# A change to a kernel

A Trainium2 kernel in Tile. Each change is traced through the code before it is run; then its result is given, and at the end why.

## The inputs

From the reference program:

~~~python
D_MODEL = 1024
BATCH = 1
SEQ = 512
DEPTH = 1
CHUNK = 64
HGRN_WIDTH = D_MODEL // 2
CONV_WIDTH = D_MODEL - HGRN_WIDTH
HGRN_EXPAND = 128
HGRN_HEADS = HGRN_WIDTH // HGRN_EXPAND
HGRN_HEAD_V = HGRN_WIDTH // HGRN_HEADS
CONV_KERNEL = 31
IN_COLS = 4 * HGRN_WIDTH + 2 * CONV_WIDTH
N_EXPERTS = 16
N_EXPERT_GROUPS = 4
EXPERTS_PER_GROUP = N_EXPERTS // N_EXPERT_GROUPS
TOP_K = 2
D_EXPERT = D_MODEL // 2
ALPHA = (2 * DEPTH) ** 0.25
BETA = (8 * DEPTH) ** -0.25
EPS = 1e-5
kernel_name = "hybrid_hgrn2_conformer_conv_grouped_moe_deepnorm"
_first_inputs = setup_inputs
_narrow_inputs = setup_inputs
~~~

The reference program's inputs, by name, type and shape:

~~~text
x: float32 [1, 512, 1024]
c: float32 [1, 1024]
ada_w: float32 [1, 1024, 6144]
ada_b: float32 [1, 6144]
w_in: float32 [1, 1024, 3072]
b_in: float32 [1, 3072]
hgrn_lb: float32 [1, 512]
hgrn_norm_w: float32 [1, 128]
conv_w: float32 [1, 31, 512]
conv_b: float32 [1, 512]
conv_ln_g: float32 [1, 512]
conv_ln_b: float32 [1, 512]
w_out: float32 [1, 1024, 1024]
b_out: float32 [1, 1024]
ln1_g: float32 [1, 1024]
ln1_b: float32 [1, 1024]
router_w: float32 [1024, 16]
router_bias: float32 [16]
w_gate: float32 [1, 16, 1024, 512]
w_up: float32 [1, 16, 1024, 512]
w_down: float32 [1, 16, 512, 1024]
ln2_g: float32 [1, 1024]
ln2_b: float32 [1, 1024]
~~~

## The kernel

This version passes the check below. Parts that the changes do not touch are left out, as marked.

~~~python
import math
from contextlib import ExitStack
from types import SimpleNamespace
import concourse.bass as bass
import concourse.tile as tile
from concourse import mybir
F32 = mybir.dt.float32
F32R = mybir.dt.float32r
F16 = mybir.dt.float16
BF16 = mybir.dt.bfloat16
I32 = mybir.dt.int32
AF = mybir.ActivationFunctionType
OP = mybir.AluOpType
AX = mybir.AxisListType
ET = mybir.EngineType
PSUM = bass.MemoryType.PSUM
# ... lines 17 to 20 left out
ALPHA = 2.0 ** 0.25
EPS = 1e-5
def bcast_rows(ap, n, parts=128):
    return bass.AP(tensor=ap.tensor, offset=ap.offset, ap=[[0, parts], [1, n]])
def router(nc, tc, K, work, psum, lg_ps):
    v, g, s = nc.vector, nc.gpsimd, nc.scalar
    sg = work.tile([128, 4, 16], F32, name="sg")
    for t in range(4):
        s.activation(sg[:, t, :], lg_ps[t], AF.Sigmoid)
    sb = work.tile([128, 4, 4, 4], F32, name="sb")
    sb16 = sb.rearrange("p t g e -> p t (g e)")
    v.tensor_tensor(sb16, sg, K.rbias[:, None, :].to_broadcast([128, 4, 16]), op=OP.add)
# ... lines 33 to 36 left out
    for d in (1, 2, 3):
        n = 4 - d
        v.tensor_tensor(cmp[:, :, :n], sbm[:, :, d:], sbm[:, :, :n], op=OP.is_gt)
        v.tensor_tensor(rank[:, :, :n], rank[:, :, :n], cmp[:, :, :n], op=OP.add)
        v.tensor_tensor(rank[:, :, d:], rank[:, :, d:], cmp[:, :, :n], op=OP.subtract)
# ... lines 42 to 46 left out
    v.tensor_reduce(gs.rearrange("p t g -> p (t g)"), tmp, axis=AX.X, op=OP.add)
    gm = work.tile([128, 4], F32, name="gm")
    v.tensor_reduce(gm, gs, axis=AX.X, op=OP.max)
    eq = work.tile([128, 4, 4], F32, name="eq")
    v.tensor_tensor(eq, gs, gm[:, :, None].to_broadcast([128, 4, 4]), op=OP.is_equal)
    v.tensor_tensor(eq, eq, K.gcode[:, None, :].to_broadcast([128, 4, 4]), op=OP.mult)
    v.tensor_reduce(gm, eq, axis=AX.X, op=OP.max)
    v.tensor_tensor(eq, eq, gm[:, :, None].to_broadcast([128, 4, 4]), op=OP.is_equal)
    v.tensor_tensor(sel, sel, eq.rearrange("p t g -> p (t g)")[:, :, None].to_broadcast([128, 16, 4]), op=OP.mult)
# ... lines 56 to 62 left out
    v.tensor_tensor(code, sel3, K.eidx[:, None, :].to_broadcast([128, 4, 16]), op=OP.mult)
    hi = work.tile([128, 4], F32, name="hi")
    v.tensor_reduce(hi, code, axis=AX.X, op=OP.max)
    sel1 = work.tile([128, 4, 16], F32, name="sel1")
    v.tensor_tensor(sel1, code, hi[:, :, None].to_broadcast([128, 4, 16]), op=OP.is_equal)
# ... lines 68 to 70 left out
    v.tensor_reduce(ws[:, 0, :], wv, axis=AX.X, op=OP.add)
    v.tensor_tensor(wv, sel1, sg, op=OP.mult)
    v.tensor_reduce(ws[:, 1, :], wv, axis=AX.X, op=OP.add)
# ... lines 74 to 76 left out
    v.tensor_tensor(ws[:, 0, :], ws[:, 0, :], ws[:, 1, :], op=OP.subtract)
# ... lines 78 to 86 left out
    v.tensor_tensor(K.cnt, cnt, K.ebase, op=OP.subtract)
    pos = work.tile([128, 4, 16], F32, name="pos")
    v.tensor_tensor(pos, car, pc[:, 0, :].rearrange("p (t e) -> p t e", t=4), op=OP.add)
    slot = work.tile([128, 2, 4], F32, name="slot")
    ps_ = work.tile([128, 4, 16], F32, name="ps_")
    v.tensor_tensor(ps_, sel3, pos, op=OP.mult)
    v.tensor_reduce(slot[:, 0, :], ps_, axis=AX.X, op=OP.add)
    v.tensor_tensor(ps_, sel1, pos, op=OP.mult)
    v.tensor_reduce(slot[:, 1, :], ps_, axis=AX.X, op=OP.add)
    v.tensor_tensor(slot[:, 0, :], slot[:, 0, :], slot[:, 1, :], op=OP.subtract)
    v.tensor_copy(K.slot, slot)
    for n, iot, dst, nc_ in ((32, K.iota32, K.dst32, 256), (64, K.iota64, K.dst64, 128)):
        parts = 128 // n
        loi = work.tile([128, 2, 4], I32, name="loi", bufs=2)
        lo = work.tile([128, 2, 4], F32, name="lo", bufs=2)
        col = work.tile([128, 2, 4], F32, name="col", bufs=2)
        v.tensor_scalar(loi, K.slot, n - 1, None, op0=OP.bitwise_and)
        v.tensor_copy(lo, loi)
        v.tensor_tensor(col, slot, lo, op=OP.subtract)
        pi = psum.tile([128, nc_], F32, name="pi")
        i = 0
        for k in range(2):
            for t in range(4):
                oh = work.tile([128, 128], F16, name="oh", bufs=3)
                v.tensor_scalar(oh, iot, lo[:, k, t:t + 1], None, op0=OP.is_equal)
                rh = work.tile([128, nc_], F16, name=f"rh{n}", bufs=3)
                v.tensor_scalar(rh, K.iotac[:, 0:256:n // 32], col[:, k, t:t + 1], K.tokc[:, k, t:t + 1],
                                op0=OP.is_equal, op1=OP.mult)
                nc.tensor.matmul(pi, oh, rh, start=i == 0, stop=i == 7)
                i += 1
        tc_ = parts / 4.0
        pad = work.tile([128, nc_], F32, name=f"pad{n}")
        v.tensor_scalar(pad, pi, 0.0, K.pad32 if n == 32 else K.pad64, op0=OP.is_equal, op1=OP.mult)
        if n == 32:
            v.scalar_tensor_tensor(dst, pi, K.qm4, pad, op0=OP.add, op1=OP.add)
            v.tensor_scalar(K.idx, dst, 2047, None, op0=OP.bitwise_and)
        else:
            half = work.tile([128, nc_], F32, name="half")
            v.tensor_scalar(half, pi, 0.5, K.hm2, op0=OP.mult, op1=OP.add)
            v.tensor_tensor(dst, half, pad, op=OP.add)
def moe_consts(nc, K, C, W):
    v, g = nc.vector, nc.gpsimd
    io = W.tile([128, 256], I32, name="io")
    g.iota(io[:, :128], pattern=[[1, 128]], base=0, channel_multiplier=-1)
    K.ident = C.tile([128, 128], F32, name="ident")
    v.tensor_scalar(K.ident, io[:, :128], 0.0, None, op0=OP.is_equal)
    K.tri = C.tile([128, 128], BF16, name="tri")
    v.tensor_scalar(K.tri, io[:, :128], 0.0, None, op0=OP.is_gt)
    K.onesb = C.tile([128, 128], BF16, name="onesb")
# ... lines 136 to 151 stand in the diff
    K.tokc = C.tile([128, 2, 4], F32, name="tokc")
    v.tensor_copy(K.tokc, io4)
    io5 = W.tile([128, 1], I32, name="io5")
    g.iota(io5, pattern=[[0, 1]], base=0, channel_multiplier=1)
    K.qm4 = C.tile([128, 1], F32, name="qm4")
    K.hm2 = C.tile([128, 1], F32, name="hm2")
    K.pad32 = C.tile([128, 1], F32, name="pad32")
    K.pad64 = C.tile([128, 1], F32, name="pad64")
    for q in range(4):
        v.memset(K.qm4[32 * q:32 * q + 32], float(q - 4))
        v.memset(K.hm2[32 * q:32 * q + 32], float(q // 2 - 2))
    v.tensor_copy(K.pad32, io5)
    v.tensor_copy(K.pad64, io5)
    v.tensor_scalar(K.pad32, K.pad32, K.qm4, 4096.0, op0=OP.subtract, op1=OP.add)
    v.tensor_scalar(K.pad64, K.pad64, K.hm2, 2048.0, op0=OP.subtract, op1=OP.add)
    K.gcode = C.tile([128, 4], F32, name="gcode")
    K.rank0 = C.tile([128, 16, 4], F32, name="rank0")
    K.eidx = C.tile([128, 16], F32, name="eidx")
    K.ebase = C.tile([128, 16], F32, name="ebase")
# ... lines 171 to 176 left out
    K.rbias = C.tile([128, 16], F32, name="rbias")
    K.wk = C.tile([128, 2, 4], F32, name="wk")
    K.slot = C.tile([128, 2, 4], I32, name="slot_i")
    K.cnt = C.tile([128, 16], I32, name="cnt_i")
    K.rexp = C.tile([128, 4], F32, name="rexp")
    v.memset(K.rexp, -0.5)
def moe_tables(K, C):
    K.idx = C.tile([128, 256], I32, name="idx_i")
    K.dst32 = C.tile([128, 256], I32, name="dst32")
    K.dst64 = C.tile([128, 128], I32, name="dst64")
    K.g2q = C.tile([128, 256], F32, name="g2q")
    K.g2h = C.tile([128, 512], F32, name="g2h")
def moe_loads(nc, K, wp, w_gate, w_up, w_down):
    def load(e):
        gu, dn = [], []
        for k in range(8):
# ... lines 193 to 195 left out
            gu.append(w)
        for f in range(4):
            w = wp.tile([128, 1024], F32, name="wt")
            nc.sync.dma_start(w, w_down[e, f * 128:(f + 1) * 128, :])
            dn.append(w)
        return gu, dn
    return load
def moe(nc, tc, K, work, psum, wload, wpre, u2d, ysd):
    v, g, s, pe = nc.vector, nc.gpsimd, nc.scalar, nc.tensor
    u2q = u2d.rearrange("t (q c) -> (t q) c", q=4)
    W = dict(wpre)
    XE = [work.tile([128, 256], F32, name=f"xe{i}", bufs=1) for i in range(4)]
    HB = [work.tile([128, 256], F32, name=f"hb{i}", bufs=1) for i in range(4)]
    def gather(e, b):
        xg = work.tile([128, 256], F32, name="xg", bufs=6) if b < 2 else XE[b % 4]
        c = e * 16 + b
        g.indirect_dma_start(out=xg, out_offset=None, in_=u2q,
                             in_offset=bass.IndirectOffsetOnAxis(ap=K.idx[:, c:c + 1], axis=0))
        return xg
    def gu(e, b, xgs, hb):
# ... lines 216 to 219 left out
        pt = psum.tile([128, 2, 4, m], F32, name="pt", bufs=2)
        for i, xg in enumerate(xgs):
            for c in range(2):
                pe.transpose(pt[:, c, :, 32 * i:32 * i + 32], xg[:, c * 128:(c + 1) * 128], K.ident)
        xT = work.tile([128, 2, 4, m], F32, name="xT", bufs=2)
        v.tensor_copy(xT, pt)
        pg = psum.tile([128, 2, cw], F32, name="pg", bufs=2)
        wgu = W[e][0]
# ... lines 228 to 232 left out
        sl = work.tile([128, cw], F32, name="sl", bufs=2)
        s.activation(sl, pg[:, 0, :], AF.Silu)
        h = HB[hb][:, :cw]
        v.tensor_tensor(h, pg[:, 1, :], sl, op=OP.mult)
        return e, b, n, hb
    def dn(e, b, n, hb):
# ... lines 239 to 242 left out
        ph = psum.tile([128, n, 128], F32, name="ph", bufs=2)
        for c in range(n):
            pe.transpose(ph[:, c, :], h[:, c * 128:(c + 1) * 128], K.ident)
        hT = work.tile([128, n, 128], F32, name="hT", bufs=2)
        v.tensor_copy(hT, ph)
        dw = 1024 // nt
        po = psum.tile([128, dw], F32, name="po", bufs=2)
        wd = W[e][1]
        for f in range(4):
            j, c = divmod(f, n)
            for q in range(nt):
                pe.matmul(po[m * q:m * q + m, :], hT[:, c, j * m:j * m + m], wd[f][:, dw * q:dw * q + dw],
                          start=f == 0, stop=f == 3)
        o = work.tile([128, dw], F32, name="o", bufs=2)
        v.tensor_tensor(o, po, K.g2q if n == 1 else K.g2h, op=OP.mult)
        dst, c = (K.dst32, e * 16 + b) if n == 1 else (K.dst64, e * 8 + b // 2)
        g.indirect_dma_start(out=ysd.rearrange("r (q c) -> (r q) c", c=dw),
                             out_offset=bass.IndirectOffsetOnAxis(ap=dst[:, c:c + 1], axis=0), in_=o, in_offset=None)
    engines = (ET.PE, ET.Activation, ET.DVE, ET.Pool)
    def extras(e, first, second):
        n_e = nc.values_load(K.cnt[0:1, e:e + 1], engines=engines, min_val=0, max_val=512)
        def level(b, prev, xgs):
            hb = next(i for i in (0, 1) if i != prev[3])
# ... lines 266 to 287 left out
    for e in range(NE):
        if e + 2 < NE:
            if e + 2 not in W:
                W[e + 2] = wload(e + 2)
# ... lines 292 to 295 left out
def layer_stats(nc, K, work, z, n, tag):
    v = nc.vector
    st = work.tile([128, n // 512, 6], F32, name=tag + "st", bufs=2)
    for i in range(n // 512):
        v.bn_stats(st[:, i, :], z[:, i * 512:(i + 1) * 512])
    mv = work.tile([128, 3], F32, name=tag + "mv", bufs=2)
    v.bn_aggr(mv[:, 0:2], st.rearrange("p a b -> p (a b)"))
    v.tensor_scalar(mv[:, 1:2], mv[:, 1:2], EPS, None, op0=OP.add)
    nc.gpsimd.tensor_tensor(mv[:, 2:3], mv[:, 1:2], K.rexp[:, 0:1], op=OP.pow)
    return mv[:, 0:1], mv[:, 2:3]
def tail(nc, tc, K, work, ysd, out):
    v, g = nc.vector, nc.gpsimd
    rows = []
    for k in range(2):
        for t in range(4):
            r = work.tile([128, 1024], F32, name=f"r{k}", bufs=2)
            nc.sync.dma_start(r, ysd[k * 512 + t * 128:k * 512 + (t + 1) * 128, :])
            rows.append(r)
    for t in range(4):
        z = K.x1a[:, t, :]
        v.scalar_tensor_tensor(z, rows[t], K.wk[:, 0, t:t + 1], z, op0=OP.mult, op1=OP.add)
    for t in range(4):
        z = K.x1a[:, t, :]
        v.scalar_tensor_tensor(z, rows[4 + t], K.wk[:, 1, t:t + 1], z, op0=OP.mult, op1=OP.add)
        mean, rstd = layer_stats(nc, K, work, z, 1024, "f")
        y = work.tile([128, 1024], F32, name="yo", bufs=2)
        v.scalar_tensor_tensor(y, z, mean, K.ln2g, op0=OP.subtract, op1=OP.mult)
        v.scalar_tensor_tensor(y, y, rstd, K.ln2b, op0=OP.mult, op1=OP.add)
        nc.sync.dma_start(out[t * 128:(t + 1) * 128, :], y)
NCH = 8
# ... lines 326 to 334 stand in the diff
    rows = W.tile([128, 128], F32, name="rows")
    v.memset(rows, 0.0)
    names = [("b_in", 24), ("conv_b", 4), ("conv_ln_g", 4), ("conv_ln_b", 4), ("c", 8)]
    r = 0
    K.c0 = {}
    for nm, n in names:
        nc.gpsimd.dma_start(rows[r:r + n, :], I[nm].rearrange("o (r c) -> (o r) c", c=128))
        K.c0[nm] = r
        r += n
    pt = psum.tile([128, 512], F32, name="ms", bufs=4)
    nc.tensor.transpose(pt[:, :128], rows, K.ident)
    K.cols = C.tile([128, 64], F32, name="cols")
    v.tensor_copy(K.cols, pt[:, :64])
    cw = W.tile([31, 512], F32, name="cw")
    nc.gpsimd.dma_start(cw, I["conv_w"][0])
    pw = psum.tile([128, 512], F32, name="ms", bufs=4)
    for m in range(4):
        nc.tensor.transpose(pw[:, m * 31:(m + 1) * 31], cw[:, m * 128:(m + 1) * 128], K.ident[:31, :31])
    K.convw = C.tile([128, 4, 31], F32, name="convw")
    v.tensor_copy(K.convw.rearrange("p m j -> p (m j)"), pw[:, :124])
    K.nbf = C.tile([128, 4], F32, name="nbf")
    v.tensor_scalar(K.nbf, K.cols[:, 4:8], -1.0, None, op0=OP.mult)
def col(K, nm, i):
    c = K.c0[nm] + i
    return K.cols[:, c:c + 1]
def mixer(nc, tc, K, I, psum, A, modd, spill, u2d):
    v, g, s, pe = nc.vector, nc.gpsimd, nc.scalar, nc.tensor
    def ms():
        return psum.tile([128, 512], F32, name="ms", bufs=4)
    def pj():
        return psum.tile([128, 512], F32, name="pj", bufs=4)
    def t2():
        return A.tile([128, 512], F32, name="t2", bufs=T2)
    def q4():
        return A.tile([128, 1024], F32, name="q4", bufs=Q4)
    def q4pair():
        a = [q4() for _ in range(2)]
        return [a[i // 2][:, (i % 2) * 512:(i % 2 + 1) * 512] for i in range(4)]
    def w4():
        return A.tile([128, 1024], F32, name="w4", bufs=W4)
    cond = A.tile([128, 8], F32, name="cond")
    cc = K.cols[:, K.c0["c"]:K.c0["c"] + 8]
    s.activation(cond, cc, AF.Sigmoid)
    v.tensor_tensor(cond, cond, cc, op=OP.mult)
    condr = A.tile([128, 8, 32], F32, name="condr")
    v.tensor_copy(condr, cond[:, :, None].to_broadcast([128, 8, 32]))
    X = K.X
    U = A.tile([128, 16, 512], F32R, name="U")
    ab = I["ada_b"]
    def ada_steps(part, pa):
        for k in range(8):
            for hf in range(2):
                w = w4()
                c0 = part * 2048 + hf * 1024
                nc.sync.dma_start(w, I["ada_w"][k * 128:(k + 1) * 128, c0:c0 + 1024])
                for jj in range(2):
                    j = hf * 2 + jj
                    pe.matmul(pa[32 * j:32 * j + 32, :], condr[:, k, :], w[:, jj * 512:(jj + 1) * 512],
                              start=k == 0, stop=k == 7)
                yield
    def ada_bias(part):
        b_ = t2()
        g.dma_start(b_, bass.AP(tensor=ab.tensor, offset=ab.offset + part * 2048, ap=[[512, 4], [0, 32], [1, 512]]))
        return b_
    x_t = I["x"].rearrange("(t p) d -> t p d", p=128)
    xns = []
    for t in range(4):
        xt = q4()
        nc.sync.dma_start(xt, x_t[t])
        xns.append(xt)
    for t in range(4):
        mean, rstd = layer_stats(nc, K, A, xns[t], 1024, "x")
        v.tensor_scalar(xns[t], xns[t], mean, rstd, op0=OP.subtract, op1=OP.mult)
    for k in range(8):
        p = pj()
        for t in range(4):
            pe.transpose(p[:, t * 128:(t + 1) * 128], xns[t][:, k * 128:(k + 1) * 128], K.ident)
        s.activation(X[:, k, :], p, AF.Copy)
    pa = ms()
    for _ in ada_steps(0, pa):
        pass
    bias1 = ada_bias(0)
    mrow = t2()
    v.tensor_tensor(mrow, pa, bias1, op=OP.add)
    pm = ms()
    for c in range(4):
        pe.transpose(pm[:, c * 128:(c + 1) * 128], mrow[:, c * 128:(c + 1) * 128], K.ident)
    mcol = A.tile([128, 4, 4], F32, name="mcol")
    v.tensor_copy(mcol, pm.rearrange("p (c j r) -> p c j r", c=4, j=4)[:, :, :, 0])
    v.tensor_scalar(mcol[:, :, 2:4], mcol[:, :, 2:4], 1.0, None, op0=OP.add)
    for k in range(8):
        sh, sc = mcol[:, k % 4, k // 4:k // 4 + 1], mcol[:, k % 4, 2 + k // 4:3 + k // 4]
# ... lines 427 to 508 stand in the diff
        v.scalar_tensor_tensor(q_[h], pq[h], col(K, "b_in", h), sgm, op0=OP.add, op1=OP.mult)
    dec = A.tile([128, 4, NCH], F32, name="dec")
    ext = A.tile([128, 4, 2, NCH], F32, name="ext")
    def decays(h):
        b = bs[h]
        bf = b.rearrange("p c i -> p (c i)")
# ... lines 515 to 555 stand in the diff
                          for x in (p, q_[h], SC[h], K.cmask4))
        for t in range(4):
            sl = slice(t * 128, (t + 1) * 128)
            pe.matmul(p5[:, t, :, 1, :], kk_[h][:, sl], q5[:, t, :, 1, :], start=True, stop=True)
            for c in range(2):
                r = t * 128 + c * 64
                pe.matmul(p[64 * c:64 * c + 32, r:r + 32], kk_[h][:, r:r + 32], q_[h][:, r:r + 32], start=True, stop=True)
        for c in range(2):
# ... lines 564 to 580 stand in the diff
            sl = slice(t * 128, (t + 1) * 128)
# ... lines 582 to 588 stand in the diff
                pu = ms()
            t, r = c // 2, (c % 2) * 64
            u_ = pu[:, (c % 4) * 128:(c % 4 + 1) * 128]
            pe.matmul(u_, kT[r:r + 64, t * 128:(t + 1) * 128], vt[t][r:r + 64, h * 128:(h + 1) * 128],
                      start=True, stop=True)
            if c == 0:
# ... lines 595 to 602 stand in the diff
            pe.matmul(p[:, sl], SC[h][:, sl], vt[t][:, h * 128:(h + 1) * 128], start=True, stop=False,
                      skip_group_check=True)
            for i in range(2):
                c = 2 * t + i
# ... lines 607 to 618 stand in the diff
                                   so[t][:, h * 128:(h + 1) * 128], op0=OP.mult, op1=OP.mult)
        return ha
    def turn(h, ha):
# ... lines 622 to 656 stand in the diff
        v.tensor_tensor(mr, pa, b_, op=OP.add)
# ... lines 658 to 684 stand in the diff
    for nm, src in (("bo", I["b_out"]), ("g1", modd[0:2, :]), ("sh2", modd[2:4, :]), ("sc2", modd[4:6, :]),
                    ("l1g", I["ln1_g"]), ("l1b", I["ln1_b"])):
        bc[nm] = q4()
        g.dma_start(bc[nm], bcast_rows(src, 1024))
    g.tensor_tensor(bc["bo"], bc["bo"], bc["g1"], op=OP.mult)
# ... lines 690 to 737 stand in the diff
            for k in range(4):
                kk = hf * 4 + k
                pe.transpose(p[:, k * 128:(k + 1) * 128], u2[:, kk * 128:(kk + 1) * 128], K.ident)
            s.activation(uT[:, hf * 4:hf * 4 + 4, :], p.rearrange("p (k j) -> p k j", k=4), AF.Copy)
        pl = ms()
# ... lines 743 to 749 stand in the diff
    with tc.If(flag > 0):
        for h in range(4):
            v.memset(SC[h], 0.0)
        for h in range(4):
            bqk = []
            for i in range(3):
                t_ = t2()
                g.dma_start(t_, spill[i, h])
                bqk.append(t_)
            b, q, k = bqk
            for lv in range(7):
                x_ = t2()
                if lv:
                    n = 1 << (lv - 1)
                    nb = 256 // n
                    bv, qv, kv, xv = (t_.rearrange("p (b u n) -> p b u n", u=2, n=n) for t_ in (b, q, k, x_))
                    mid = bv[:, :, 0, n - 1:n].to_broadcast([128, nb, n])
                    v.tensor_tensor(xv[:, :, 1, :], bv[:, :, 1, :], mid, op=OP.subtract)
                    v.tensor_tensor(xv[:, :, 0, :], mid, bv[:, :, 0, :], op=OP.subtract)
                    s.activation(x_, x_, AF.Exp)
                    v.tensor_tensor(xv[:, :, 1, :], xv[:, :, 1, :], qv[:, :, 1, :], op=OP.mult)
                    v.tensor_tensor(xv[:, :, 0, :], xv[:, :, 0, :], kv[:, :, 0, :], op=OP.mult)
                    left = right = x_
                else:
                    left, right = k, q
                p = ms()
                for t in range(4):
                    sl = slice(t * 128, (t + 1) * 128)
                    pe.matmul(p[:, sl], left[:, sl], right[:, sl], start=True, stop=True)
                v.copy_predicated(SC[h].rearrange("p (t j) -> p t j", t=4), K.lmask[:, lv, None, :].to_broadcast([128, 4, 128]),
                                  p.rearrange("p (t j) -> p t j", t=4))
def mix_consts(nc, K, C, W):
    v, g = nc.vector, nc.gpsimd
    K.smask = C.tile([128, 512], BF16, name="smask")
    v.memset(K.smask, 1.0)
    v.memset(K.smask.rearrange("p (c i) -> p c i", i=64)[:, :, 0:1], 0.0)
    st = W.tile([128, 3, 128], I32, name="st")
    g.iota(st[:, 0, :], pattern=[[0, 128]], base=0, channel_multiplier=1)
    g.iota(st[:, 1, :], pattern=[[1, 128]], base=0, channel_multiplier=0)
    v.tensor_tensor(st[:, 2, :], st[:, 0, :], st[:, 1, :], op=OP.bitwise_xor)
# ... lines 790 to 796 stand in the diff
    for lv in range(1, 7):
        v.tensor_scalar(sh, st[:, 2, :], lv - 1, None, op0=OP.logical_shift_right)
        v.scalar_tensor_tensor(K.lmask[:, lv, :], sh, 1.0, lt, op0=OP.is_equal, op1=OP.mult)
        v.tensor_tensor(K.cmask, K.cmask, K.lmask[:, lv, :], op=OP.max)
    K.cmask4 = C.tile([128, 512], mybir.dt.uint8, name="cmask4")
    v.tensor_copy(K.cmask4.rearrange("p (t j) -> p t j", t=4), K.cmask[:, None, :].to_broadcast([128, 4, 128]))
    K.bvo = C.tile([128, 2, 512], F32, name="bvo")
    K.nw = C.tile([128, 128], F32, name="nw")
    K.lg = C.tile([128, 4, 16], F32, name="lg")
def hybrid(tc, ctx, I, out):
    nc = tc.nc
    K = SimpleNamespace()
    modd = nc.dram_tensor("modd", (8, 512), F32, kind="Internal").ap()
    spill = nc.dram_tensor("spill", (3, 4, 128, 512), F32, kind="Internal").ap()
    u2d = nc.dram_tensor("u2d", (T, D), F32, kind="Internal").ap()
    ysd = nc.dram_tensor("ysd", (2 * T + 64, D), F32, kind="Internal").ap()
    C = ctx.enter_context(tc.tile_pool(name="C", bufs=1))
    K.X = C.tile([128, 8, 512], F32, name="X")
    with tc.tile_pool(name="ps", bufs=1, space=PSUM) as ps:
        with tc.tile_pool(name="W", bufs=1) as W:
            moe_consts(nc, K, C, W)
            mix_consts(nc, K, C, W)
            load_smalls(nc, K, C, W, ps, I)
        b = I["b_in"]
# ... lines 821 to 827 stand in the diff
        moe_tables(K, tb)
        nc.gpsimd.dma_start(K.g2q, bass.AP(tensor=modd.tensor, offset=modd.offset + 6 * 512, ap=[[256, 4], [0, 32], [1, 256]]))
        nc.gpsimd.dma_start(K.g2h, bass.AP(tensor=modd.tensor, offset=modd.offset + 6 * 512, ap=[[512, 2], [0, 64], [1, 512]]))
        load = moe_loads(nc, K, wp, I["w_gate"][0], I["w_up"][0], I["w_down"][0])
        pre = {0: load(0), 1: load(1)}
        with tc.tile_pool(name="rp", bufs=1, space=PSUM) as rp, tc.tile_pool(name="rw", bufs=1) as rw:
            router(nc, tc, K, rw, rp, [K.lg[:, t, :] for t in range(4)])
        with tc.tile_pool(name="mp", bufs=1, space=PSUM) as mp, tc.tile_pool(name="mw", bufs=1) as mw:
            moe(nc, tc, K, mw, mp, load, pre, u2d, ysd)
    with tc.tile_pool(name="tw", bufs=1) as tw:
        K.ln2g = tw.tile([128, D], F32, name="ln2g")
        K.ln2b = tw.tile([128, D], F32, name="ln2b")
        nc.scalar.dma_start(K.ln2g, bcast_rows(I["ln2_g"], D))
        nc.scalar.dma_start(K.ln2b, bcast_rows(I["ln2_b"], D))
        tail(nc, tc, K, tw, ysd, out)
_INS = ["x", "c", "ada_w", "ada_b", "w_in", "b_in", "hgrn_norm_w", "conv_w", "conv_b", "conv_ln_g", "conv_ln_b",
        "w_out", "b_out", "ln1_g", "ln1_b", "router_w", "router_bias", "w_gate", "w_up", "w_down", "ln2_g", "ln2_b"]
def kernel(**inputs):
    import numpy as _np
    import concourse.bacc as _bacc
    from concourse.bass_utils import run_bass_kernel_spmd as _run
    nc = _bacc.Bacc("TRN2", target_bir_lowering=False, num_devices=1)
    arrays, I = {}, {}
    for name in _INS:
        a = _np.ascontiguousarray(inputs[name])
        arrays[f"in_{name}_dram"] = a
        I[name] = nc.dram_tensor(f"in_{name}_dram", a.shape, mybir.dt.from_np(a.dtype), kind="ExternalInput").ap()
    for name in ("x", "ada_w", "w_in", "w_out"):
        I[name] = I[name][0]
    out = nc.dram_tensor("out_0_dram", (1, T, D), F32, kind="ExternalOutput").ap()
    with tile.TileContext(nc) as tc:
        with ExitStack() as ctx:
            hybrid(tc, ctx, I, out[0])
    r = _run(nc, [arrays], core_ids=[0])
    return r.results[0]["out_0_dram"]
~~~

## The check

Each version is built for the chip and then run in the instruction-level simulator with its race detector on. The run must end, and the outputs must be finite and agree with the reference within bounds. A version can fail by a data race, a semaphore race, a deadlock, NaN or inf, wrong values, a read of memory that it has not written, or a refusal by the build. The simulator fills memory that was never written with NaN and refuses most reads of bytes that still belong to an earlier tile. Tile gives a tile its slot at its first write; tiles of one tag take their slots in the order in which the code first writes them, while other ready work may be reordered; a deadlock over slots is found when the kernel is built. The race detector takes semaphore waits and drains, with what follows from them, as order. Queue order serves between TensorE's matmuls and transposes, except in the row-tile case below; on another engine it does not order a compute instruction's write after an earlier compute instruction's read, whatever the distance. It also counts as data races, when nothing orders them, two engines on one PSUM bank and 32-partition quadrant, reads included; two matmuls from different row tiles of one tiling mode into one bank and quadrant; and two Pool instructions in which different Q7 cores both read or both write the same 16 partitions, the cores being counted from each operand's start partition. A wait on an engine's compute instruction covers its earlier compute instructions. Most reads of SBUF or PSUM bytes last written under another tensor's name are refused, padding included.

## Change 1, to the kernel above

~~~diff
--- before.py
+++ after.py
@@ -136,16 +136,16 @@
     v.memset(K.onesb, 1.0)
     io2 = W.tile([128, 256], I32, name="io2")
     g.iota(io2, pattern=[[32, 256]], base=0, channel_multiplier=0)
-    K.iota256 = C.tile([128, 256], F32, name="iota256")
+    K.iota256 = C.tile([128, 256], F16, name="iota256")
     v.tensor_copy(K.iota256, io2)
     K.iotac = K.iota256
     io6 = W.tile([128, 2, 64], I32, name="io6")
     g.iota(io6, pattern=[[0, 2], [1, 64]], base=0, channel_multiplier=0)
-    K.iota64 = C.tile([128, 128], F32, name="iota64")
+    K.iota64 = C.tile([128, 128], F16, name="iota64")
     v.tensor_copy(K.iota64, io6.rearrange("p a b -> p (a b)"))
     io3 = W.tile([128, 4, 32], I32, name="io3")
     g.iota(io3, pattern=[[0, 4], [1, 32]], base=0, channel_multiplier=0)
-    K.iota32 = C.tile([128, 128], F32, name="iota32")
+    K.iota32 = C.tile([128, 128], F16, name="iota32")
     v.tensor_copy(K.iota32, io3.rearrange("p a b -> p (a b)"))
     io4 = W.tile([128, 2, 4], I32, name="io4")
     g.iota(io4, pattern=[[2048, 2], [512, 4]], base=4, channel_multiplier=4)
@@ -326,9 +326,9 @@
 Q4 = 11
 T2 = 8
 W4 = 4
-WB = 4
-NACT = 7
-CB = 3
+WB = 3
+NACT = 8
+SB = 4
 LIM = 80.0
 def load_smalls(nc, K, C, W, psum, I):
     v = nc.vector
@@ -427,82 +427,110 @@
         s.activation(U[:, k, :], X[:, k, :], AF.Identity, bias=sh, scale=sc)
         v.tensor_scalar(X[:, k, :], X[:, k, :], sc, sh, op0=OP.mult, op1=OP.add)
         v.tensor_tensor(U[:, 8 + k, :], X[:, k, :], U[:, k, :].bitcast(F32), op=OP.subtract)
-    def wstep(src, eng=None):
-        raw = w4().rearrange("p (k n) -> p k n", k=2)
-        nc.sync.dma_start(raw, src.rearrange("(k p) n -> p k n", p=128))
-        H = A.tile([128, 2, 512], F32R, name="wH", bufs=WB)
-        L = A.tile([128, 2, 512], F32R, name="wL", bufs=WB)
-        s.activation(H, raw, AF.Copy)
-        (eng or g).tensor_tensor(L, raw, H.bitcast(F32), op=OP.subtract)
-        return H, L
-    w_in = I["w_in"]
-    fill = []
-    def filler(n=1):
-        for _ in range(n):
-            while fill:
-                try:
-                    next(fill[0])
-                    break
-                except StopIteration:
-                    fill.pop(0)
-    def project(gi, channel_major):
+    w_in, w_out = I["w_in"], I["w_out"]
+    srcs = [w_in[st * 256:(st + 1) * 256, gi * 512:(gi + 1) * 512] for gi in (4, 5, 1, 0, 2, 3) for st in range(4)]
+    srcs += [w_out[st * 256:(st + 1) * 256, n * 512:(n + 1) * 512] for n in range(2) for st in range(4)]
+    raws, parts = {}, {}
+    def fetch(i):
+        if i < len(srcs) and i not in raws:
+            raws[i] = w4().rearrange("p (k n) -> p k n", k=2)
+            nc.sync.dma_start(raws[i], srcs[i].rearrange("(k p) n -> p k n", p=128))
+    def split(i, eng=None):
+        if i < len(srcs) and i not in parts:
+            fetch(i)
+            if i == 31:
+                H, L = (A.tile([128, 1024], F32, name="w4", bufs=W4).bitcast(F32R).rearrange("p (k n) -> p k n", k=2)
+                        for _ in range(2))
+            else:
+                H = A.tile([128, 2, 512], F32R, name="wH", bufs=WB)
+                L = A.tile([128, 2, 512], F32R, name="wL", bufs=WB)
+            s.activation(H, raws[i], AF.Copy)
+            (eng or g).tensor_tensor(L, raws[i], H.bitcast(F32), op=OP.subtract)
+            parts[i] = H, L
+    def step(i, out, channel_major):
+        split(i + 2)
+        fetch(i + 4)
+        H, L = parts[i]
+        for kk in range(2):
+            k = (i % 4) * 2 + kk
+            for m in range(4):
+                sl = slice(m * 128, (m + 1) * 128)
+                if channel_major:
+                    prods = ((H[:, kk, sl], U[:, k, :]), (H[:, kk, sl], U[:, 8 + k, :]), (L[:, kk, sl], U[:, k, :]))
+                else:
+                    prods = ((U[:, k, sl], H[:, kk, :]), (U[:, k, sl], L[:, kk, :]), (U[:, 8 + k, sl], H[:, kk, :]))
+                for j, (x, y) in enumerate(prods):
+                    pe.matmul(out[m], x, y, start=k == 0 and j == 0, stop=k == 7 and j == 2)
+    dve, act = [], []
+    def fill(nd, na):
+        for q, n in ((dve, nd), (act, na)):
+            for _ in range(min(n, len(q))):
+                q.pop(0)()
+    def project(gi, channel_major, between=None, nd=0, na=0):
         out = [pj() for _ in range(4)]
         for st in range(4):
-            H, L = wstep(w_in[st * 256:(st + 1) * 256, gi * 512:(gi + 1) * 512])
-            for kk in range(2):
-                k = st * 2 + kk
-                for m in range(4):
-                    sl = slice(m * 128, (m + 1) * 128)
-                    if channel_major:
-                        prods = ((H[:, kk, sl], U[:, k, :]), (H[:, kk, sl], U[:, 8 + k, :]), (L[:, kk, sl], U[:, k, :]))
-                    else:
-                        prods = ((U[:, k, sl], H[:, kk, :]), (U[:, k, sl], L[:, kk, :]), (U[:, 8 + k, sl], H[:, kk, :]))
-                    for i, (a, b) in enumerate(prods):
-                        pe.matmul(out[m], a, b, start=k == 0 and i == 0, stop=k == 7 and i == 2)
-            filler()
+            step(gi * 4 + st, out, channel_major)
+            if between:
+                between(st)
+            fill(nd, na)
         return out
+    for i in range(4):
+        fetch(i)
+    split(0, v)
+    split(1)
     ap_ = A.tile([128, 4, 542], F32, name="apad")
-    v.memset(ap_[:, :, 0:30], 0.0)
+    g.memset(ap_[:, :, 0:30], 0.0)
     ca = []
-    for m, p in enumerate(project(4, True)):
+    for m, p in enumerate(project(0, True)):
         t_ = A.tile([128, 512], F32, name="cv", bufs=4)
         s.activation(t_, p, AF.Identity, bias=col(K, "b_in", 16 + m))
         ca.append(t_)
-    for m, p in enumerate(project(5, True)):
+    for m, p in enumerate(project(1, True)):
         sgm = t2()
         s.activation(sgm, p, AF.Sigmoid, bias=col(K, "b_in", 20 + m))
         v.tensor_tensor(ap_[:, m, 30:542], ca[m], sgm, op=OP.mult)
     acc = [A.tile([128, 512], F32, name="cv", bufs=4) for _ in range(4)]
-    def conv(m):
-        nd = 31 - NACT
-        part = A.tile([128, 512], F32, name="cpart", bufs=2)
-        for j in range(nd, 31):
-            pr = part if j == nd else t2()
+    part = [A.tile([128, 512], F32, name="cpart", bufs=4) for _ in range(4)]
+    nd = 31 - NACT
+    def conv_act(m, j):
+        def f():
+            pr = part[m] if j == nd else t2()
             s.activation(pr, ap_[:, m, j:j + 512], AF.Copy, scale=K.convw[:, m, j:j + 1])
             if j > nd:
-                g.tensor_tensor(part, part, pr, op=OP.add)
-        v.tensor_scalar(acc[m], ap_[:, m, 0:512], K.convw[:, m, 0:1], col(K, "conv_b", m), op0=OP.mult, op1=OP.add)
-        for j in range(1, nd):
-            v.scalar_tensor_tensor(acc[m], ap_[:, m, j:j + 512], K.convw[:, m, j:j + 1], acc[m], op0=OP.mult, op1=OP.add)
-        v.tensor_tensor(acc[m], acc[m], part, op=OP.add)
+                g.tensor_tensor(part[m], part[m], pr, op=OP.add)
+        return f
+    def conv_dve(m, j):
+        def f():
+            w = K.convw[:, m, j:j + 1]
+            if j == 0:
+                v.tensor_scalar(acc[m], ap_[:, m, 0:512], w, col(K, "conv_b", m), op0=OP.mult, op1=OP.add)
+            else:
+                v.scalar_tensor_tensor(acc[m], ap_[:, m, j:j + 512], w, acc[m], op0=OP.mult, op1=OP.add)
+        return f
+    for m in range(4):
+        dve += [conv_dve(m, j) for j in range(nd)]
+        act += [conv_act(m, j) for j in range(nd, 31)]
     kk_ = q4pair()
     q_ = q4pair()
     bs = []
-    pf = project(1, True)
+    pf = project(2, True, nd=6, na=2)
     for h in range(4):
         s.activation(kk_[h], pf[h], AF.Sigmoid, bias=K.nbf[:, h:h + 1], scale=-1.0)
+    fa = []
     for h in range(4):
         a_ = t2()
         s.activation(a_, pf[h], AF.Abs, bias=col(K, "b_in", 4 + h))
-        f_ = t2()
+        f_ = A.tile([128, NCH, 64], F32, name="bb", bufs=4).rearrange("p c i -> p (c i)")
         v.tensor_scalar(f_, pf[h], col(K, "b_in", 4 + h), 0.0, op0=OP.add, op1=OP.min)
+        fa.append((a_, f_))
+    def logs(h):
+        a_, f_ = fa[h]
         s.activation(a_, a_, AF.Exp, scale=-1.0)
         s.activation(a_, a_, AF.Ln, bias=1.0)
-        v.tensor_tensor(f_, f_, a_, op=OP.subtract)
-        b = A.tile([128, NCH, 64], F32, name="bb", bufs=4)
-        v.tensor_tensor_scan(b.rearrange("p c i -> p (c i)"), K.smask, f_, 0.0, op0=OP.mult, op1=OP.add)
-        bs.append(b)
-    pq = project(0, True)
+        v.tensor_tensor(a_, f_, a_, op=OP.subtract)
+        v.tensor_tensor_scan(f_, K.smask, a_, 0.0, op0=OP.mult, op1=OP.add)
+        bs.append(f_.rearrange("p (c i) -> p c i", c=NCH))
+    pq = project(3, True, between=logs, nd=5, na=2)
     for h in range(4):
         sgm = t2()
         s.activation(sgm, pq[h], AF.Sigmoid, bias=col(K, "b_in", h))
@@ -515,41 +543,41 @@
         nc.sync.dma_start(spill[0, h], bf)
         nc.sync.dma_start(spill[1, h], q_[h])
         nc.sync.dma_start(spill[2, h], kk_[h])
-        ef = t2()
-        s.activation(ef, bf, AF.Exp)
-        v.tensor_copy(dec[:, h, :], ef.rearrange("p (c i) -> p c i", c=NCH)[:, :, 63])
-        g.tensor_tensor(X[:, h, :], q_[h], ef, op=OP.mult)
         df = t2()
         d = df.rearrange("p (c i) -> p c i", c=NCH)
         v.tensor_tensor(d, b, b[:, :, 31:32].to_broadcast([128, NCH, 64]), op=OP.subtract)
         v.tensor_copy(ext[:, h, 0, :], d[:, :, 0])
         v.tensor_scalar(ext[:, h, 1, :], d[:, :, 63], -1.0, None, op0=OP.mult)
+        ef = t2()
+        s.activation(ef, bf, AF.Exp)
+        e3 = t2()
+        s.activation(e3, df, AF.Exp)
+        s.activation(df, df, AF.Exp, scale=-1.0)
         e2f = t2()
         v.tensor_tensor(e2f.rearrange("p (c i) -> p c i", c=NCH), b[:, :, 63:64].to_broadcast([128, NCH, 64]), b,
                         op=OP.subtract)
         s.activation(e2f, e2f, AF.Exp)
+        g.tensor_tensor(X[:, h, :], q_[h], ef, op=OP.mult)
+        v.tensor_copy(dec[:, h, :], ef.rearrange("p (c i) -> p c i", c=NCH)[:, :, 63])
         g.tensor_tensor(X[:, 4 + h, :], kk_[h], e2f, op=OP.mult)
-        e3 = t2()
-        s.activation(e3, df, AF.Exp)
         v.tensor_tensor(q_[h], q_[h], e3, op=OP.mult)
-        s.activation(df, df, AF.Exp, scale=-1.0)
         v.tensor_tensor(kk_[h], kk_[h], df, op=OP.mult)
-    for h in range(4):
-        decays(h)
+    vt = q4pair()
+    pv = project(4, False, between=decays, nd=4, na=2)
+    for t, p in enumerate(pv):
+        v.tensor_tensor(vt[t], p, K.bvo[:, 0, :], op=OP.add)
     exm = A.tile([128, 1], F32, name="exm")
     v.tensor_reduce(exm, ext.rearrange("p a b c -> p (a b c)"), axis=AX.X, op=OP.max)
-    px = ms()
-    pe.transpose(px[0:1, 0:128], exm, K.ident)
     exr = A.tile([1, 1], F32, name="exr")
-    v.tensor_reduce(exr, px[0:1, 0:128], axis=AX.X, op=OP.max)
     bad = A.tile([1, 1], I32, name="bad")
-    v.tensor_scalar(bad, exr, LIM, None, op0=OP.is_gt)
-    vt = q4pair()
-    for t, p in enumerate(project(2, False)):
-        v.tensor_tensor(vt[t], p, K.bvo[:, 0, :], op=OP.add)
+    def check():
+        px = ms()
+        pe.transpose(px[0:1, 0:128], exm, K.ident)
+        v.tensor_reduce(exr, px[0:1, 0:128], axis=AX.X, op=OP.max)
+        v.tensor_scalar(bad, exr, LIM, None, op0=OP.is_gt)
     SC = q4pair()
     for h in range(4):
-        g.memset(SC[h], 0.0)
+        v.memset(SC[h], 0.0)
     def scores(h):
         p = ms()
         p5, q5, m5, c5 = (x.rearrange("p (t c u i) -> p t c u i", c=2, u=2, i=32)
@@ -564,17 +592,7 @@
             v.copy_predicated(m5[:, :, c, 1, :], c5[:, :, c, 1, :], p5[:, :, c, 1, :])
             rows = slice(64 * c, 64 * c + 32)
             v.copy_predicated(m5[rows, :, c, 0, :], c5[rows, :, c, 0, :], p5[rows, :, c, 0, :])
-    so = q4pair()
-    for t, p in enumerate(project(3, False)):
-        v.tensor_tensor(so[t], p, K.bvo[:, 1, :], op=OP.add)
-        sgm = t2()
-        s.activation(sgm, so[t], AF.Sigmoid)
-        g.tensor_tensor(so[t], so[t], sgm, op=OP.mult)
-        g.tensor_tensor(so[t].rearrange("p (h j) -> p h j", h=4), so[t].rearrange("p (h j) -> p h j", h=4),
-                        K.nw[:, None, :].to_broadcast([128, 4, 128]), op=OP.mult)
-    def put_h(i, p):
-        s.activation(U[:, i, :], p, AF.Copy)
-        v.tensor_tensor(U[:, 8 + i, :], p, U[:, i, :].bitcast(F32), op=OP.subtract)
+    SS = {}
     def states(h):
         pk = ms()
         for t in range(4):
@@ -582,7 +600,9 @@
             pe.transpose(pk[:, sl], X[:, 4 + h, sl], K.ident)
         kT = t2()
         s.activation(kT, pk, AF.Copy)
-        S = A.tile([128, 7, 128], F32, name="S", bufs=2)
+        return kT
+    def states2(h, kT):
+        S = A.tile([128, 7, 128], F32, name="S", bufs=SB)
         pu = None
         for c in range(7):
             if c % 4 == 0:
@@ -595,8 +615,29 @@
                 v.tensor_copy(S[:, 0, :], u_)
             else:
                 v.scalar_tensor_tensor(S[:, c, :], S[:, c - 1, :], dec[:, h, c:c + 1], u_, op0=OP.mult, op1=OP.add)
-        return S
-    def outputs(h, S):
+        SS[h] = S
+    kTs = {}
+    def heads(st):
+        kTs[st] = states(st)
+        scores(st)
+        if st == 0:
+            check()
+        states2(st, kTs[st])
+    po = project(5, False, between=heads, nd=1, na=2)
+    so = q4pair()
+    for t, p in enumerate(po):
+        v.tensor_tensor(so[t], p, K.bvo[:, 1, :], op=OP.add)
+        sgm = t2()
+        s.activation(sgm, so[t], AF.Sigmoid)
+        g.tensor_tensor(so[t], so[t], sgm, op=OP.mult)
+        g.tensor_tensor(so[t].rearrange("p (h j) -> p h j", h=4), so[t].rearrange("p (h j) -> p h j", h=4),
+                        K.nw[:, None, :].to_broadcast([128, 4, 128]), op=OP.mult)
+    general(nc, tc, K, A, ms, bad, spill, SC, t2)
+    def put_h(i, p):
+        s.activation(U[:, i, :], p, AF.Copy)
+        v.tensor_tensor(U[:, 8 + i, :], p, U[:, i, :].bitcast(F32), op=OP.subtract)
+    def outputs(h):
+        S = SS[h]
         p = ms()
         for t in range(4):
             sl = slice(t * 128, (t + 1) * 128)
@@ -607,12 +648,16 @@
                 if c:
                     pe.matmul(p[64 * i:64 * i + 64, sl], X[:, h, c * 64:(c + 1) * 64], S[:, c - 1, :],
                               start=False, stop=i == 1, skip_group_check=True)
+        return p
+    def rms(h, p):
         sq = t2()
         s.activation(sq, p, AF.Square)
         r_ = A.tile([128, 2, 4], F32, name="rr", bufs=2)
         v.tensor_reduce(r_[:, 0, :], sq.rearrange("p (t j) -> p t j", t=4), axis=AX.X, op=OP.add)
         v.tensor_scalar(r_[:, 0, :], r_[:, 0, :], 1.0 / 128, EPS, op0=OP.mult, op1=OP.add)
         g.tensor_tensor(r_[:, 1, :], r_[:, 0, :], K.rexp, op=OP.pow)
+        return r_
+    def gated(h, p, r_):
         ha = t2().rearrange("p (t j) -> p t j", t=4)
         for t in range(4):
             v.scalar_tensor_tensor(ha[:, t, :], p[:, t * 128:(t + 1) * 128], r_[:, 1, t:t + 1],
@@ -622,35 +667,9 @@
         pt = ms()
         for t in range(4):
             pe.transpose(pt[:, t * 128:(t + 1) * 128], ha[:, t, :], K.ident)
-        put_h(h, pt)
-    def conv_norm():
-        cn = []
-        for t in range(4):
-            p = ms()
-            for m in range(4):
-                pe.transpose(p[:, m * 128:(m + 1) * 128], acc[m][:, t * 128:(t + 1) * 128], K.ident)
-            st = A.tile([128, 6], F32, name="cst", bufs=2)
-            v.bn_stats(st, p)
-            mv = A.tile([128, 3], F32, name="cmv", bufs=2)
-            v.bn_aggr(mv[:, 0:2], st)
-            v.tensor_scalar(mv[:, 1:2], mv[:, 1:2], EPS, None, op0=OP.add)
-            g.tensor_tensor(mv[:, 2:3], mv[:, 1:2], K.rexp[:, 0:1], op=OP.pow)
-            c_ = t2()
-            v.tensor_scalar(c_, p, mv[:, 0:1], mv[:, 2:3], op0=OP.subtract, op1=OP.mult)
-            cn.append(c_)
-        for m in range(4):
-            p = ms()
-            for t in range(4):
-                pe.transpose(p[:, t * 128:(t + 1) * 128], cn[t][:, m * 128:(m + 1) * 128], K.ident)
-            ga, be = col(K, "conv_ln_g", m), col(K, "conv_ln_b", m)
-            sgm = t2()
-            s.activation(sgm, p, AF.Sigmoid, bias=be, scale=ga)
-            l_ = t2()
-            v.tensor_scalar(l_, p, ga, be, op0=OP.mult, op1=OP.add)
-            v.tensor_tensor(l_, l_, sgm, op=OP.mult)
-            put_h(4 + m, l_)
+        return pt
     def ada_rest(i):
-        pa = ms()
+        pa = pj()
         yield from ada_steps(i + 1, pa)
         b_ = ada_bias(i + 1)
         mr = t2()
@@ -658,27 +677,61 @@
         for j in range(4):
             g.dma_start(modd[i * 4 + j:i * 4 + j + 1, :], mr[32 * j:32 * j + 1, :])
         yield
+    def ada_chain():
+        for i in range(2):
+            yield from ada_rest(i)
+    adas = ada_chain()
+    def more_ada(n):
+        for _ in range(n):
+            next(adas, None)
+    ph, rh, hh = {}, {}, {}
     for h in range(4):
-        scores(h)
-    for m in range(CB):
-        conv(m)
-    general(nc, tc, K, A, ms, bad, spill, SC, t2)
-    fill += [ada_rest(0), ada_rest(1)]
-    S = {0: states(0), 1: states(1)}
-    has = {}
-    for h in range(4):
-        has[h] = outputs(h, S[h])
-        filler(4)
-        if h + 2 < 4:
-            S[h + 2] = states(h + 2)
+        ph[h] = outputs(h)
+        rh[h] = rms(h, ph[h])
+        fill(6, 3)
+        more_ada(3)
         if h:
-            turn(h - 1, has[h - 1])
-        filler(4)
-    turn(3, has[3])
-    for m in range(CB, 4):
-        conv(m)
-    filler(100)
-    conv_norm()
+            hh[h - 1] = gated(h - 1, ph[h - 1], rh[h - 1])
+            pt = turn(h - 1, hh[h - 1])
+            more_ada(2)
+            put_h(h - 1, pt)
+    hh[3] = gated(3, ph[3], rh[3])
+    more_ada(4)
+    put_h(3, turn(3, hh[3]))
+    fill(200, 200)
+    for m in range(4):
+        v.tensor_tensor(acc[m], acc[m], part[m], op=OP.add)
+    more_ada(100)
+    cn = []
+    for t in range(4):
+        p = ms()
+        for m in range(4):
+            pe.transpose(p[:, m * 128:(m + 1) * 128], acc[m][:, t * 128:(t + 1) * 128], K.ident)
+        st = A.tile([128, 6], F32, name="cst", bufs=2)
+        v.bn_stats(st, p)
+        mv = A.tile([128, 3], F32, name="cmv", bufs=2)
+        v.bn_aggr(mv[:, 0:2], st)
+        v.tensor_scalar(mv[:, 1:2], mv[:, 1:2], EPS, None, op0=OP.add)
+        g.tensor_tensor(mv[:, 2:3], mv[:, 1:2], K.rexp[:, 0:1], op=OP.pow)
+        cn.append((p, mv))
+    for t in range(4):
+        p, mv = cn[t]
+        c_ = t2()
+        v.tensor_scalar(c_, p, mv[:, 0:1], mv[:, 2:3], op0=OP.subtract, op1=OP.mult)
+        cn[t] = c_
+    split(24)
+    split(25)
+    for m in range(4):
+        p = ms()
+        for t in range(4):
+            pe.transpose(p[:, t * 128:(t + 1) * 128], cn[t][:, m * 128:(m + 1) * 128], K.ident)
+        ga, be = col(K, "conv_ln_g", m), col(K, "conv_ln_b", m)
+        sgm = t2()
+        s.activation(sgm, p, AF.Sigmoid, bias=be, scale=ga)
+        l_ = t2()
+        v.tensor_scalar(l_, p, ga, be, op0=OP.mult, op1=OP.add)
+        v.tensor_tensor(l_, l_, sgm, op=OP.mult)
+        put_h(4 + m, l_)
     xz = X.rearrange("p (t a) n -> p t (a n)", t=4)
     nc.sync.dma_start(xz, I["x"].rearrange("(t p) d -> p t d", p=128))
     bc = {}
@@ -690,48 +743,39 @@
     g.tensor_scalar(bc["sc2"], bc["sc2"], 1.0, 0.0, op0=OP.add, op1=OP.add)
     for t in range(4):
         v.scalar_tensor_tensor(xz[:, t, :], xz[:, t, :], ALPHA, bc["bo"], op0=OP.mult, op1=OP.add)
-    w_out = I["w_out"]
-    def out_mm(p, t, k, H, L):
-        sl = slice(t * 128, (t + 1) * 128)
-        for i, (a, b) in enumerate(((U[:, k, sl], H), (U[:, k, sl], L), (U[:, 8 + k, sl], H))):
-            pe.matmul(p, a, b, start=k == 0 and i == 0, stop=k == 7 and i == 2)
     def residual(t, n, p, eng):
         ns = slice(n * 512, (n + 1) * 512)
         y = t2()
         v.tensor_tensor(y, p, bc["g1"][:, ns], op=OP.mult)
         eng.tensor_tensor(xz[:, t, ns], xz[:, t, ns], y, op=OP.add)
-    p0 = [pj() for _ in range(4)]
-    for st in range(4):
-        H, L = wstep(w_out[st * 256:(st + 1) * 256, 0:512])
-        for kk in range(2):
-            for t in range(4):
-                out_mm(p0[t], t, st * 2 + kk, H[:, kk, :], L[:, kk, :])
+    rw = A.tile([128, 8, 16], F32, name="rw")
+    g.dma_start(rw, I["router_w"].rearrange("(k p) e -> p k e", p=128))
+    p0 = project(6, False)
     for t in range(4):
         residual(t, 0, p0[t], g)
-    rw = A.tile([128, 8, 16], F32, name="rw")
-    g.dma_start(rw, I["router_w"].rearrange("(k p) e -> p k e", p=128))
-    HL = [wstep(w_out[st * 256:(st + 1) * 256, 512:1024]) for st in range(4)]
-    for t in range(4):
-        p = pj()
-        for k in range(8):
-            H, L = HL[k // 2]
-            out_mm(p, t, k, H[:, k % 2, :], L[:, k % 2, :])
-        residual(t, 1, p, v)
+    split(30)
+    split(31)
+    zt = {}
+    def norm1(t):
         z = xz[:, t, :]
-        last = t == 3
         mean, rstd = layer_stats(nc, K, A, z, 1024, "z")
-        def norm(dst, src, mean, rstd, gain, shift):
-            v.scalar_tensor_tensor(dst, src, mean, gain, op0=OP.subtract, op1=OP.mult)
-            if last:
-                v.scalar_tensor_tensor(dst, dst, rstd, shift, op0=OP.mult, op1=OP.add)
-            else:
-                s.activation(dst, dst, AF.Copy, scale=rstd)
-                g.tensor_tensor(dst, dst, shift, op=OP.add)
-        norm(z, z, mean, rstd, bc["l1g"], bc["l1b"])
+        norm(t, z, z, mean, rstd, bc["l1g"], bc["l1b"])
+    def norm(t, dst, src, mean, rstd, gain, shift):
+        v.scalar_tensor_tensor(dst, src, mean, gain, op0=OP.subtract, op1=OP.mult)
+        if t >= 2:
+            v.scalar_tensor_tensor(dst, dst, rstd, shift, op0=OP.mult, op1=OP.add)
+        else:
+            s.activation(dst, dst, AF.Copy, scale=rstd)
+            g.tensor_tensor(dst, dst, shift, op=OP.add)
+    def norm2(t):
+        z = xz[:, t, :]
         mean, rstd = layer_stats(nc, K, A, z, 1024, "z")
         u2 = q4()
-        norm(u2, z, mean, rstd, bc["sc2"], bc["sh2"])
+        norm(t, u2, z, mean, rstd, bc["sc2"], bc["sh2"])
         nc.sync.dma_start(u2d[t * 128:(t + 1) * 128, :], u2)
+        zt[t] = u2
+    def logits(t):
+        u2 = zt[t]
         uT = q4().rearrange("p (k j) -> p k j", k=8)
         for hf in range(2):
             p = ms()
@@ -743,7 +787,24 @@
         for k in range(8):
             pe.matmul(pl[:, :16], uT[:, k, :], rw[:, k, :], start=k == 0, stop=k == 7)
         v.tensor_copy(K.lg[:, t, :], pl[:, :16])
-        s.activation(z, z, AF.Copy, scale=ALPHA)
+        s.activation(xz[:, t, :], xz[:, t, :], AF.Copy, scale=ALPHA)
+    for t in range(4):
+        p = pj()
+        sl = slice(t * 128, (t + 1) * 128)
+        for k in range(8):
+            H, L = parts[28 + k // 2]
+            for j, (x, y) in enumerate(((U[:, k, sl], H[:, k % 2, :]), (U[:, k, sl], L[:, k % 2, :]),
+                                        (U[:, 8 + k, sl], H[:, k % 2, :]))):
+                pe.matmul(p, x, y, start=k == 0 and j == 0, stop=k == 7 and j == 2)
+        residual(t, 1, p, v)
+        norm1(t)
+        if t >= 1:
+            norm2(t - 1)
+        if t >= 2:
+            logits(t - 2)
+    norm2(3)
+    logits(2)
+    logits(3)
 def general(nc, tc, K, A, ms, bad, spill, SC, t2):
     v, g, s, pe = nc.vector, nc.gpsimd, nc.scalar, nc.tensor
     flag = nc.values_load(bad[0:1, 0:1], engines=(ET.PE, ET.Activation, ET.DVE, ET.Pool), min_val=0, max_val=1)
@@ -790,7 +851,7 @@
     lt = W.tile([128, 128], F32, name="lt")
     v.tensor_tensor(lt, st[:, 0, :], st[:, 1, :], op=OP.is_lt)
     K.lmask = C.tile([128, 7, 128], mybir.dt.uint8, name="lmask")
-    K.cmask = C.tile([128, 128], mybir.dt.uint8, name="cmask")
+    K.cmask = W.tile([128, 128], mybir.dt.uint8, name="cmask")
     sh = W.tile([128, 128], I32, name="sh")
     v.tensor_scalar(K.lmask[:, 0, :], st[:, 2, :], 0.0, None, op0=OP.is_equal)
     v.tensor_copy(K.cmask, K.lmask[:, 0, :])
@@ -821,7 +882,7 @@
         nc.gpsimd.dma_start(K.bvo, bass.AP(tensor=b.tensor, offset=b.offset + 1024, ap=[[0, 128], [512, 2], [1, 512]]))
         nc.gpsimd.dma_start(K.nw, bcast_rows(I["hgrn_norm_w"], 128))
         nc.gpsimd.dma_start(K.rbias, bcast_rows(I["router_bias"], 16))
-        with tc.tile_pool(name="A", bufs=1) as A:
+        with tc.tile_pool(name="A", bufs=1) as A, tc.manual_schedule():
             mixer(nc, tc, K, I, ps, A, modd, spill, u2d)
     K.x1a = K.X.rearrange("p (t a) n -> p t (a n)", t=4)
     with tc.tile_pool(name="tb", bufs=1) as tb, tc.tile_pool(name="wp", bufs=36) as wp:
~~~

### Trace

**Step 1, the hunks.**
- Iotas: `K.iota256`, `K.iota64` and `K.iota32` go from F32 to F16.
- Constants: `WB` 4 to 3, `NACT` 7 to 8, new `SB = 4`, `CB` gone.
- `wstep` becomes `fetch`/`split`/`step` over 32 `srcs`, on tags `w4`, `wH`, `wL`. `split(31)` takes two `w4` tiles for H and L.
- `conv` becomes closures in `dve` and `act`; `cpart` has 4 bufs.
- `f_` moves into tag `bb`, and the scan writes back into it.
- `decays` is reordered and runs between projection steps, as do `logs` and `heads`.
- `check` is wrapped in a function; the `SC` memsets move to Vector; `S` gets 4 bufs.
- `general` is called after project(5).
- `outputs` splits into `outputs`, `rms` and `gated`. `ada_rest` takes `pj()`.
- `conv_norm` is inlined with its loop split in two: statistics for four t, then four `c_`. Tag `cmv` keeps `bufs=2`.
- The output projection and norms are pipelined over t.
- `K.cmask` moves to pool `W`.
- The mixer runs inside `tc.manual_schedule()`.

**Step 2, F16 iotas.** The largest value is 32*255 = 8160. Below 8192, fp16 spacing is at most 4, so every multiple of 32 is exact; the other two iotas stay at 63 or below. The scalars `lo` and `col` remain F32, and the Vector engine computes in fp32. The comparisons keep their meaning.

**Step 3, is `K.cmask` read after `W` closes?** Its printed readers are the max loop and `v.tensor_copy(K.cmask4...)`, both in `mix_consts`. `scores` takes `K.cmask4`. No later reader is printed.

**Step 4, SBUF space, in bytes per partition.**
- X 16384, U 32768, q4 45056, t2 16384, w4 16384, wH and wL 24576: 151552.
- apad 8672, cv 8192, cpart 8192, bb 8192, S 14336, condr 1024: 200160.
- Small A tiles (cond 32, mcol 64, dec 128, ext 256, exm/exr/bad 96, rr 64, cst 64, cmv 64, rw 512, statistics 384): 1664, giving 201824.
- C: the `moe_consts` tiles 2848; cols, convw and nbf 800; smask 1024, lmask 896, cmask4 512, bvo 4096, nw 512, lg 256. That is 10944.

The total is 212768 against about 212,800, so very few bytes are spare. Lines 171 to 176 are left out and could hold a small tile. The printed lines fit.

**Step 5, `srcs` indices.** The order (4, 5, 1, 0, 2, 3) makes project(0) group 4, (1) group 5, (2) group 1, (3) group 0, (4) group 2 and (5) group 3. project(6) is w_out n=0 and `parts[28 + k // 2]` is n=1. Each matches its consumer.

**Step 6, `w4` and `wH` slots in code order.** Fetches 0 to 3 fill four slots. step(0) does split(2) and fetch(4); raws[0] was already consumed by split(0). At step(23), split(25) and fetch(27) are done, so raws[26] and raws[27] stay live while `ada_steps` uses `w4`. Two slots remain in the free pool, each freed by its own matmuls. For wH, step(i) holds parts i, i+1, i+2: three of three, and part i-1 was finished by the previous step. At the end, split(30) follows step(27), leaving 28, 29, 30. split(31) holds raws[31], H and L, plus raws[30], already read: four at most. Every release precedes its reuse.

**Step 7, convolution closures.** `act` has 4*8 = 32 entries, and four projections pop 2*4 each: 32. `dve` has 4*23 = 92: 24 + 20 + 16 + 4 = 64, then 24 in the head loop, and `fill(200, 200)` pops the last 4. `acc[m]` follows `ca[m]` in tag `cv`, and all `ca` reads end after project(1). `part[m]` is first written at j = 23, before any add.

**Step 8, `t2` and `bb`.** Four `a_` stay live through project(3), with one `sgm` or `pr` at a time beside them: within 8. `v.tensor_tensor(a_, f_, a_)` reads `f_` before the scan overwrites it. `decays` uses four transient tiles.

**Step 9, row tiles in `states2`.** Even c uses rows 0 to 63 and odd c rows 64 to 127, into one bank `pu`. Can two of these matmuls run unordered? Between them stands a Vector read of `u_`, and Tile serializes same-bank accesses of different engines. c = 3 to c = 4 changes to a new `pu`. The order runs through Vector.

**Step 10, PSUM rings.** `heads` uses pk, p, px and two pu in turn, each evacuated promptly. In the head loop, `ph[h-1]`, `ph[h]` and `pt` are live: three of four `ms`. `pa` in `pj()` comes after `po` is read. In the statistics loop four `p` fill the four `ms` slots, and no fifth is asked for before the `c_` reads.

**Step 11, `rr`.** At h = 2, `r_` reuses r_0's slot. `gated(0)` ran in iteration h = 1, so two bufs suffice.

**Step 12, `cmv`.** The loop writes `mv = A.tile([128, 3], F32, name="cmv", bufs=2)`, then `v.bn_aggr(mv[:, 0:2], st)`, then `cn.append((p, mv))`. The last reader of each mv is `v.tensor_scalar(c_, p, mv[:, 0:1], mv[:, 2:3], ...)` in the second loop.
- t = 0: slot 0, still to be read by c_0.
- t = 1: slot 1, still to be read by c_1.
- t = 2: `bn_aggr` needs a slot, and both are held. The first release is c_0, which the code issues after the statistics of t = 2 and t = 3.

In the old `conv_norm`, `c_` stood in the same trip, so two bufs were enough. Could c_0 be moved forward? Both instructions are on Vector, and the mixer is now under `tc.manual_schedule()`, whose name and use point to code order. Then `bn_aggr` of t = 2 waits for c_0, queued behind it on a strict FIFO engine. That is a cycle. Only a scheduler still free to reorder would lift c_0 ahead.

**Step 13, remaining places.** `cst` is read at once by `bn_aggr`. `zst` and `zmv` are each consumed before two more arise. q4 holds six `bc` tiles plus at most three `u2` and a `uT` or so, within 11. `general` has four `t2` live at once in its code order while nothing else there is pinned. No other tag is over-held.

**Step 14, weighing.** The values and the printed space sum hold. The `cmv` tag needs four live tiles with two slots, and the releasing reads come later on the same queue. With the code order kept, the build should find a slot deadlock before anything is simulated. The remaining doubt is whether `manual_schedule` really fixes that order, and the thin space margin comes behind it. The forecast is a deadlock at the third `bn_aggr` of the convolution norm.

Verdict before the run: it deadlocks (chance of passing: 13 in 100).

### Result

The version deadlocked.

~~~text
DeadlockException: Deadlock detected!
Tile cmv_2387 (needed by I-2388, InstBNStatsAggregate from kernel.py::713) is waiting for a slot of tag 'cmv' (without tag= or offset=, a tile's tag is its name) of pool 'A' (bufs=2); all of that tag's slots are held by cmv_2365, cmv_2376.
Tile w4_2547 (needed by I-2548, InstDMACopy from kernel.py::437) is waiting for a slot of tag 'w4' (without tag= or offset=, a tile's tag is its name) of pool 'A' (bufs=4); all of that tag's slots are held by w4_1528, w4_1606, w4_2487, w4_2517.
If the tiles on a line above must be live at the same time, raise bufs= for their tag or give some of them another tag.
  line 919, in kernel: with tile.TileContext(nc) as tc:
~~~

## Trying a fix

Step 12 found this fault. `cmv_2365` and `cmv_2376` are its t = 0 and t = 1, and `I-2388` is the third `bn_aggr`. `w4_2547`, fetch(30), follows from it: split(26), which frees an older slot, stands behind the stall. Four `cmv` tiles need four slots.

~~~diff
--- before.py
+++ after.py
@@ -710,5 +710,5 @@
         st = A.tile([128, 6], F32, name="cst", bufs=2)
         v.bn_stats(st, p)
-        mv = A.tile([128, 3], F32, name="cmv", bufs=2)
+        mv = A.tile([128, 3], F32, name="cmv", bufs=4)
         v.bn_aggr(mv[:, 0:2], st)
         v.tensor_scalar(mv[:, 1:2], mv[:, 1:2], EPS, None, op0=OP.add)
~~~

With four slots, no statistics trip waits for a `c_` read that comes later in code order. split(26) can then run and release the slot that fetch(30) wants; `w4` needs no fifth buffer. Two more padded tiles add 64 bytes to the sum of step 4. The other tags release before reuse in code order. The risks are left-out tiles and a race or wrong value that the deadlock hid. Chance of passing: 82 in 100.

The patched version passed the check.

The run confirms that four `cmv` slots end the slot deadlock, and that no second fault was hidden: the `w4` wait went with it, at an unchanged `bufs=W4`. On a chip the patched version was not run. The patch cures the fault and adds no order. It gives up 64 bytes per partition and no part of the change. The printed code shows no other place to mend.

## Why change 1 failed

The rule is in the message: a tile waits while all slots of its tag are held. A slot comes free only after the last use of its tile, write or read, and here that last use is a read that belongs to a later loop. The stop shows that no reordering rescued it. The old `conv_norm` used the same `bufs=2`, but made `c_` in the same trip, which protected it.

On a chip. The build stops while the instructions are being ordered, so no program exists and nothing reaches a chip.

The trace in hindsight. The forecast was right. Step 12 decided it, down to the third `bn_aggr`. It read code order from the name `manual_schedule()`, a guess; the result settles that no reordering helped.

Step 8 has a false phrase: "Four `a_` stay live through project(3)". `logs(h)` holds the last reader of each, so one is released per projection step. Its conclusion stands.

Step 4 rested on left-out lines. Its sum recounts to 212768. The patched version takes 64 bytes more by that sum, 212832, and it was built and passed, so the doubt about space is settled.

Step 6 recounts correctly, and so does "No other tag is over-held" in step 13: with only `cmv` raised, the patched version passes.

To carry over. When a loop is split so that tiles made in the first half are read in the second, count the trips against `bufs` for every tag kept across the split. Here `p` had four slots for four trips and `cmv` had two.
